# A change to a kernel

A Trainium2 kernel in Tile for eight cores. Each change is traced through the code before it is run; then its result is given, and at the end why.

## The inputs

From the reference program:

~~~python
D_MODEL = 1024
BATCH = 1
SEQ = 512
DEPTH = 2
GRID_W = 64
CTX_LEN = 256
HEAD_DIM = 64
ATTN_DIM = D_MODEL // 2
N_Q_HEADS = ATTN_DIM // HEAD_DIM
N_KV_HEADS = N_Q_HEADS // 4
Q_PER_KV = N_Q_HEADS // N_KV_HEADS
KV_DIM = N_KV_HEADS * HEAD_DIM
GMLP_DIM = D_MODEL - ATTN_DIM
GMLP_GROUP_DIM = 128
N_GMLP_GROUPS = GMLP_DIM // GMLP_GROUP_DIM
CHUNK = 128
MIX_DIM = ATTN_DIM + GMLP_DIM
IN_DIM = ATTN_DIM + 2 * KV_DIM + 2 * GMLP_DIM
FF_DIM = 4 * D_MODEL
Q_BLOCK = 128
ROPE_THETA = 10000.0
EPS = 1e-6
N_MOD = 6
kernel_name = "hybrid_gmlp_gqa_prefix_dit"
_drawn_inputs = setup_float32
def setup_float32(seed: int = 0) -> dict:
    key = jax.random.key(0)
    ks = jax.random.split(key, 17)
    f32 = jnp.float32
    nrm = lambda k, shape, s: (jax.random.normal(k, shape, f32) * s)
    gain = lambda k, shape: 1.0 + 0.02 * jax.random.normal(k, shape, f32)
    return {
        "x": nrm(ks[0], (BATCH, SEQ, D_MODEL), 1.0),
        "c": nrm(ks[1], (BATCH, D_MODEL), 1.0),
        "ctx": nrm(ks[2], (BATCH, CTX_LEN, D_MODEL), 1.0),
        "c_ctx": nrm(ks[3], (D_MODEL,), 1.0),
        "w_mod": nrm(ks[4], (DEPTH, D_MODEL, N_MOD * D_MODEL), D_MODEL ** -0.5),
        "b_mod": nrm(ks[5], (DEPTH, N_MOD * D_MODEL), 0.02),
        "norm1_g": gain(ks[6], (DEPTH, D_MODEL)),
        "w_in": nrm(ks[7], (DEPTH, D_MODEL, IN_DIM), D_MODEL ** -0.5),
        "q_norm_g": gain(ks[8], (DEPTH, HEAD_DIM)),
        "k_norm_g": gain(ks[9], (DEPTH, HEAD_DIM)),
        "gmlp_norm_g": gain(ks[10], (DEPTH, GMLP_DIM)),
        "w_spatial": nrm(ks[11], (DEPTH, N_GMLP_GROUPS, CHUNK, CHUNK), CHUNK ** -0.5),
        "b_spatial": gain(ks[12], (DEPTH, N_GMLP_GROUPS, CHUNK)),
        "w_out": nrm(ks[13], (DEPTH, MIX_DIM, D_MODEL), MIX_DIM ** -0.5),
        "norm2_g": gain(ks[14], (DEPTH, D_MODEL)),
        "w_ff1": nrm(ks[15], (DEPTH, D_MODEL, FF_DIM), D_MODEL ** -0.5),
        "w_ff2": nrm(ks[16], (DEPTH, FF_DIM, D_MODEL), FF_DIM ** -0.5),
    }
def setup_float32(seed=0):
    import zlib
    import numpy as np
    out = dict(_drawn_inputs(seed))
    spreads = {}
    factors = {'ctx': 3.367,
     'norm1_g': 4.145,
     'q_norm_g': 8.0,
     'k_norm_g': 8.0,
     'gmlp_norm_g': 7.095,
     'b_spatial': 7.271,
     'norm2_g': 2.863}
    for name, (base, spread) in spreads.items():
        noise = np.random.default_rng([zlib.crc32(name.encode()), seed]).standard_normal(out[name].shape)
        drawn = base * np.exp(spread * noise) if base else spread * noise
        out[name] = __import__('jax').numpy.asarray(drawn.astype(out[name].dtype))
    for name, factor in factors.items():
        out[name] = (out[name] * factor).astype(out[name].dtype)
    return out
def setup_inputs():
    return {k: jnp.asarray(v).astype(jnp.bfloat16) for k, v in setup_float32(0).items()}
~~~

## The kernel

This version passes the check below. Lines that stand in the diff are not repeated here, as marked.

~~~python
import numpy as np
import concourse.bass as bass
from concourse import mybir
BF = mybir.dt.bfloat16
F32 = mybir.dt.float32
ACTF = mybir.ActivationFunctionType
ALU = mybir.AluOpType
AX = mybir.AxisListType
ALL = ("core_a", "core_b", "hbm")
GROUPS = [list(range(8))]
EPS = 1e-6
def input_shard_spec():
    return {
        "c": (None, ALL),
        "c_ctx": (ALL,),
        "w_mod": (None, ALL, None),
        "w_ff1": (None, None, ALL),
        "w_ff2": (None, ALL, None),
        "w_spatial": (None, ("core_a", "core_b"), None, None),
        "b_spatial": (None, ("core_a", "core_b"), None),
        "gmlp_norm_g": (None, ("core_a", "core_b")),
    }
def rope_table():
    t = np.arange(512)
    inv = 10000.0 ** (-np.arange(16, dtype=np.float32) / 16)
    pos = np.stack([t // 64, t % 64], axis=1).astype(np.float32)
    ang = pos[:, :, None] * inv[None, None, :]
    cos, sin = np.cos(ang), np.sin(ang)
    c = np.stack([cos, cos], axis=2).reshape(512, 64)
    s = np.stack([-sin, sin], axis=2).reshape(512, 64)
# ... lines 31 to 42 stand in the diff
    def ct(name, shape, dt=F32):
        return cp.tile(shape, dt, name=name)
    def wt(tag, shape, dt=F32):
        return wp.tile(shape, dt, name=tag, tag=tag)
    def p1(shape, dt=F32):
# ... lines 48 to 108 stand in the diff
        part(640 + jk * 64, 64, w[:, :, 320:384])
        part(jg * 128, 128, w[:, :, 0:128])
# ... lines 111 to 127 stand in the diff
        S.dma_start(out=tab[:, g, 1], in_=ctab[bass.ds(2 * g + 1 - hs, 1)].rearrange("o p t d -> (o p) t d"))
    gq = ct("gq", [128, 2, 64], BF)
    gk = ct("gk", [128, 2, 64], BF)
    S.dma_start(out=gq[:], in_=ins["q_norm_g"][:, :].unsqueeze(0).broadcast_to([128, 2, 64]))
    S.dma_start(out=gk[:], in_=ins["k_norm_g"][:, :].unsqueeze(0).broadcast_to([128, 2, 64]))
    wsp = ct("wsp", [128, 2, 128], BF)
    S.dma_start(out=wsp[:], in_=ins["w_spatial"][:, :, :, :].rearrange("l o p q -> p (l o) q"))
    bsp = ct("bsp", [128, 2, 128], BF)
# ... lines 136 to 218 stand in the diff
            ss = p1([128, 32])
# ... lines 220 to 274 stand in the diff
            MS = ct(f"MS{l}", [128, 8, 2 if last else 3, 2, 16], BF)
            cidx = {2: 0, 0: 2, 1: 4}
            for g in order:
                Hg = H[0][g][:].rearrange("p r (k t) -> p r k t", k=8)
# ... lines 279 to 360 stand in the diff
                    for lo in range(0, nk * 128, 512):
                        hi = min(lo + 512, nk * 128)
                        T.matmul(ps[:, lo:hi], qT[r, g, :], kT[r, lo // 128:hi // 128, :].rearrange("p c t -> p (c t)"), start=True, stop=True)
                    mx = wt("mx", [128, 1])
# ... lines 365 to 383 stand in the diff
            rx = RX[l][:].rearrange("p (j h) (g t i) -> p j t g h i", h=2, t=2, i=16)
            py = p2([128, 8, 128])
# ... lines 386 to 394 stand in the diff
                V.tensor_tensor(t[:], py[:, :, g * 32:(g + 1) * 32], bk(m[:, 2, :, y]), ALU.mult)
                V.tensor_tensor(X[g][:], X[g][:], t[:], ALU.add)
                norm_send(l, 1, g, 1)
            for g in gs:
# ... lines 399 to 413 stand in the diff
                    for ni in range(2):
                        n = np_ * 2 + ni
                        for k in range(4):
                            T.matmul(pf[:, ni, :], wf2[l][:, k, n * 128:(n + 1) * 128], h1[:, k, :], start=(k == 0), stop=(k == 3))
                    o = FS[:, :, np_ * 2:np_ * 2 + 2, :]
                    i = pf[:].rearrange("p n (s t) -> p s n t", s=8)
                    if np_ % 2:
# ... lines 421 to 434 stand in the diff
                    px = p1([128, 2, 128], BF)
                    for k in range(8):
                        q = k // 2
# ... lines 438 to 445 stand in the diff
~~~

## The check

Each version is built for the chip and then run in the instruction-level simulator with its race detector on. The run must end, and the outputs must be finite and agree with the reference within bounds. A version can fail by a data race, a semaphore race, a deadlock, NaN or inf, wrong values, a read of memory that it has not written, or a refusal by the build. The simulator fills memory that was never written with NaN and refuses most reads of bytes that still belong to an earlier tile. Tile gives a tile its slot at its first write; tiles of one tag take their slots in the order in which the code first writes them, while other ready work may be reordered; a deadlock over slots is found when the kernel is built.

## Change 1, to the kernel above

~~~diff
--- before.py
+++ after.py
@@ -31,12 +31,8 @@
     return np.stack([c, s], axis=1).reshape(4, 128, 2, 64).astype(np.float32)
 def kernel(tc, ins, outs):
     nc = tc.nc
-    V, S, G, T, SY = nc.vector, nc.scalar, nc.gpsimd, nc.tensor, nc.sync
-    const = tc.sbuf_pool(name="const", bufs=1)
-    work = tc.sbuf_pool(name="work", bufs=2)
-    psA = tc.psum_pool(name="psA", bufs=2)
-    psB = tc.psum_pool(name="psB", bufs=4)
-    with const as cp, work as wp, psA as pa, psB as pb:
+    with tc.sbuf_pool(name="const", bufs=1) as cp, tc.sbuf_pool(name="work", bufs=2) as wp, \
+            tc.psum_pool(name="psA", bufs=2) as pa, tc.psum_pool(name="psB", bufs=4) as pb:
         body(tc, nc, ins, outs, cp, wp, pa, pb)
 def body(tc, nc, ins, outs, cp, wp, pa, pb):
     V, S, G, T, SY = nc.vector, nc.scalar, nc.gpsimd, nc.tensor, nc.sync
@@ -48,61 +44,41 @@
         return pb.tile(shape, dt, name="p1", tag="p1")
     def p2(shape, dt=F32):
         return pa.tile(shape, dt, name="p2", tag="p2")
-    I32 = mybir.dt.int32
-    def after(a, *bs):
-        for b_ in bs:
+    def gate(dma, ev):
+        if ev is not None:
             tc.add_manual_dep(
-                a.ins, b_.ins.name,
-                mybir.DependencyInfo(mybir.DependencyClass.NoSync, mybir.DependencyReason.DATA),
-                reason="activation table order")
-    def lnexp_table(*prev):
-        ld = S.preload_act_table_set("natural_log_exp_and_others")
-        after(ld, *prev)
-        return ld
-    def rsqrt_dve(x, shape):
-        y = wt("rq_y", shape)
-        a = wt("rq_a", shape)
-        V.tensor_scalar(y[:].bitcast(I32), x.bitcast(I32), 1, None, ALU.logical_shift_right)
-        V.tensor_scalar(y[:].bitcast(I32), y[:].bitcast(I32), -1.0, float(0x5F1FFFF9), ALU.mult, ALU.add)
-        for c0, c1 in ((-0.703952253, 1.68191391), (-0.5, 1.5), (-0.5, 1.5)):
-            V.scalar_tensor_tensor(a[:], y[:], c0, y[:], ALU.mult, ALU.mult)
-            V.tensor_tensor(a[:], a[:], x, ALU.mult)
-            V.scalar_tensor_tensor(y[:], a[:], c1, y[:], ALU.add, ALU.mult)
-        return y
-    pid_s = nc.sync.partition_id()
-    pid_a = nc.scalar.partition_id()
-    pid_v = nc.vector.partition_id()
-    jg = pid_s // 2
-    jk = pid_s // 4
-    hs = pid_a % 2
-    hv = (pid_v % 2) * 16
-    hw = 16 - hv
+                dma.ins, ev.ins.name,
+                mybir.DependencyInfo(mybir.DependencyClass.Sync, mybir.DependencyReason.DATA),
+                reason="load window")
+    S.preload_act_table_set("natural_log_exp_and_others")
     ctab = nc.inline_tensor(rope_table(), name="rope_tab")
-    ident_d = nc.inline_tensor(np.eye(128, dtype=np.float32), name="ident_tab")
     cc_f = ct("cc_f", [128, 2], BF)
     S.dma_start(out=cc_f[:, 0:1], in_=ins["c"][:, :].rearrange("o p -> p o"))
     S.dma_start(out=cc_f[:, 1:2], in_=ins["c_ctx"][:].unsqueeze(1))
     wmod = [cp.tile([128, 6144], BF, name="wmod0", tag="wmod")]
     SY.dma_start(out=wmod[0][:, 0:2048], in_=ins["w_mod"][0, :, 0:2048])
-    x_tok = ct("x_tok", [96, 1024], BF)
-    xv = ins["x"][:, :, :].rearrange("o (c s i) d -> (o s) c i d", c=4, s=8, i=16)
-    cv = ins["ctx"][:, :, :].rearrange("o (c s i) d -> (o s) c i d", c=2, s=8, i=16)
-    for c in range(4):
-        S.dma_start(out=x_tok[c * 16:(c + 1) * 16, :], in_=xv[bass.ds(pid_a, 1), c].rearrange("o i d -> (o i) d"))
-    for c in range(2):
-        S.dma_start(out=x_tok[64 + c * 16:64 + (c + 1) * 16, :], in_=cv[bass.ds(pid_a, 1), c].rearrange("o i d -> (o i) d"))
-    SY.dma_start(out=wmod[0][:, 2048:6144], in_=ins["w_mod"][0, :, 2048:6144])
     vec = ct("vec", [128, 128], BF)
     S.dma_start(out=vec[0:96, :], in_=ins["b_mod"][:, :].rearrange("l (a p) -> (l a) p", p=128))
     S.dma_start(out=vec[96:112, :], in_=ins["norm1_g"][:, :].rearrange("l (a p) -> (l a) p", p=128))
     S.dma_start(out=vec[112:128, :], in_=ins["norm2_g"][:, :].rearrange("l (a p) -> (l a) p", p=128))
-    ident = ct("ident", [128, 128], BF)
-    G.dma_start(out=ident[:], in_=ident_d[:, :])
+    pid_s = nc.sync.partition_id()
+    x_tok = ct("x_tok", [96, 1024], BF)
+    xv = ins["x"][:, :, :].rearrange("o (c s i) d -> (o s) c i d", c=4, s=8, i=16)
+    cv = ins["ctx"][:, :, :].rearrange("o (c s i) d -> (o s) c i d", c=2, s=8, i=16)
+    for c in range(2):
+        SY.dma_start(out=x_tok[64 + c * 16:64 + (c + 1) * 16, :], in_=cv[bass.ds(pid_s, 1), c].rearrange("o i d -> (o i) d"))
+    for c in range(4):
+        SY.dma_start(out=x_tok[c * 16:(c + 1) * 16, :], in_=xv[bass.ds(pid_s, 1), c].rearrange("o i d -> (o i) d"))
+    jg = pid_s // 2
+    jk = pid_s // 4
+    pid_v = nc.vector.partition_id()
+    hv = (pid_v % 2) * 16
+    hw = 16 - hv
     win, win_u, wout, wf1, wf2 = [], [], [], [], []
     wi = ins["w_in"]
-    def load_in(l):
+    def load_in(l, ev=None):
         def part(col, n, dst):
-            SY.dma_start(out=dst, in_=wi[l].rearrange("(k p) n -> p k n", p=128)[:, :, bass.ds(col, n)])
+            gate(SY.dma_start(out=dst, in_=wi[l].rearrange("(k p) n -> p k n", p=128)[:, :, bass.ds(col, n)]), ev)
         w = ct(f"win{l}", [128, 8, 384], BF)
         u = ct(f"wu{l}", [128, 8, 128], BF)
         part(512 + jk * 64, 64, w[:, :, 256:320])
@@ -111,17 +87,27 @@
         part(1280 + jg * 128, 128, w[:, :, 128:256])
         part(768 + jg * 128, 128, u[:])
         win.append(w); win_u.append(u)
-    def load_out(l):
+    def load_out(l, ev=None):
         w = cp.tile([128, 8, 1024], BF, name=f"wout{l}", tag="wout")
-        SY.dma_start(out=w[:], in_=ins["w_out"][l].rearrange("(k p) n -> p k n", p=128))
+        src = ins["w_out"][l].rearrange("(k p) n -> p k n", p=128)
+        for h in range(2):
+            gate(SY.dma_start(out=w[:, 4 * h:4 * h + 4], in_=src[:, 4 * h:4 * h + 4]), ev)
         wout.append(w)
-    def load_ff(l):
+    def load_f1(l, ev=None):
         a = ct(f"wf1_{l}", [128, 8, 512], BF)
-        SY.dma_start(out=a[:], in_=ins["w_ff1"][l].rearrange("(k p) n -> p k n", p=128))
+        gate(SY.dma_start(out=a[:], in_=ins["w_ff1"][l].rearrange("(k p) n -> p k n", p=128)), ev)
+        wf1.append(a)
+    def load_f2(l, ev=None):
         c = ct(f"wf2_{l}", [128, 4, 1024], BF)
-        SY.dma_start(out=c[:], in_=ins["w_ff2"][l].rearrange("(k p) n -> p k n", p=128))
-        wf1.append(a); wf2.append(c)
+        gate(SY.dma_start(out=c[:], in_=ins["w_ff2"][l].rearrange("(k p) n -> p k n", p=128)), ev)
+        wf2.append(c)
+    def load_mod1(ev):
+        w = cp.tile([128, 6144], BF, name="wmod1", tag="wmod")
+        gate(SY.dma_start(out=w[:], in_=ins["w_mod"][1]), ev)
+        wmod.append(w)
     load_in(0)
+    pid_a = nc.scalar.partition_id()
+    hs = pid_a % 2
     tab = ct("tab", [128, 2, 2, 2, 64])
     for g in range(2):
         S.dma_start(out=tab[:, g, 0], in_=ctab[bass.ds(hs + 2 * g, 1)].rearrange("o p t d -> (o p) t d"))
@@ -136,83 +122,74 @@
     S.dma_start(out=bsp[:], in_=ins["b_spatial"][:, :, :].rearrange("l o p -> o l p").broadcast_to([128, 2, 128]))
     gng_r = ct("gng_r", [2, 128], BF)
     S.dma_start(out=gng_r[:], in_=ins["gmlp_norm_g"][:, :])
-    load_out(0)
-    load_ff(0)
-    load_in(1)
-    load_ff(1)
+    ident = ct("ident", [128, 128], BF)
+    G.memset(ident[:], 1.0)
+    G.affine_select(out=ident[:], in_=ident[:], compare_op=ALU.is_equal, fill=0.0, base=0,
+                    pattern=[[-1, 128]], channel_multiplier=1)
     ones = ct("ones", [128, 128], BF)
     V.memset(ones[:], 1.0 / 1024)
-    RM = [ct(f"RM{l}", [128, 8, 96]) for l in range(2)]
+    RM = [ct("RM0a", [128, 8, 32]), ct("RM0b", [128, 8, 64]), ct("RM1", [128, 8, 96])]
     H = [[ct(f"H{b}_{g}", [128, 8, 256], BF) for g in range(3)] for b in range(2)]
     RX = [ct(f"RX{l}", [128, 8, 96 if l == 0 else 64], BF) for l in range(2)]
-    RF = [[ct(f"RF_{g}", [128, 8, 256], BF) for g in range(3)]] * 2
-    RO = [ct(f"RO{g}", [128, 8, 256], BF) for g in range(2)]
-    shared = [t[:] for t in RM + H[0] + H[1] + RX + RF[0] + RO]
-    nsem = 40
-    with tc.collective(replica_groups=GROUPS, shared_outs=shared, sems=nsem) as cc:
+    RF = [ct(f"RF_{g}", [128, 8, 256], BF) for g in range(3)]
+    shared = [t[:] for t in RM + H[0] + H[1] + RX + RF]
+    with tc.collective(replica_groups=GROUPS, shared_outs=shared, sems=32) as cc:
         sems = iter(cc.sems)
-        def ag(dst, src, pat="R p f -> S p R f"):
+        def send(dst, src, **kw):
             s = next(sems)
-            inc = cc.remote_dma_broadcast_einops(dst, src, remote_sem=s, repeat=pat)
+            inc = cc.remote_dma_broadcast_einops(dst, src, remote_sem=s, **kw)
             cc.wait_inc(s, inc, acquire=[dst])
-        def a2a(dst, src, pat="R p S f -> S p R f"):
-            s = next(sems)
-            inc = cc.remote_dma_broadcast_einops(dst, src, remote_sem=s, rearrange=pat)
-            cc.wait_inc(s, inc, acquire=[dst])
-        tabs = [lnexp_table()]
-        lnexps, gelus = [], []
+        def ag(dst, src):
+            send(dst, src, repeat="R p f -> S p R f")
+        def a2a(dst, src):
+            send(dst, src, rearrange="R p S f -> S p R f")
         cf = ct("cf", [128, 2])
         th = ct("th", [128, 2])
         V.tensor_copy(cf[:], cc_f[:])
         V.tensor_scalar(th[:], cf[:], -1.0, 80.0, ALU.mult, ALU.min)
-        a = S.activation(th[:], th[:], ACTF.Exp)
-        after(a, tabs[-1])
-        lnexps.append(a)
+        S.activation(th[:], th[:], ACTF.Exp)
         V.tensor_scalar(th[:], th[:], 1.0, None, ALU.add)
         V.reciprocal(th[:], th[:])
         V.tensor_tensor(cf[:], cf[:], th[:], ALU.mult)
         sc = ct("sc", [128, 4], BF)
         V.tensor_copy(sc[:, 0:2], cf[:])
         V.tensor_tensor(sc[:, 2:4], cf[:], sc[:, 0:2], ALU.subtract)
-        pv = p1([128, 128], BF)
-        T.transpose(pv[:], vec[:], ident[:])
         vecT = ct("vecT", [128, 128])
-        V.tensor_copy(vecT[:], pv[:])
-        pg = p1([128, 2], BF)
-        T.transpose(pg[:], gng_r[:], ident[0:2, 0:2])
         gng = ct("gng", [128, 2])
-        V.tensor_copy(gng[:], pg[:])
-        M = []
-        def mod_send(l):
-            ps = p1([128, 48, 4])
-            for f in range(48):
-                T.matmul(ps[:, f, :], wmod[l][:, f * 128:(f + 1) * 128], sc[:], start=True, stop=True)
-            mp = ct(f"mp{l}", [128, 96])
+        M = [ct(f"M{l}", [128, 6, 8, 2]) for l in range(2)]
+        A = [ct(f"A{l}", [128, 2, 8, 2]) for l in range(2)]
+        def mod_send(l, f0, f1, rm):
+            n = f1 - f0
+            ps = p1([128, n, 4])
+            for f in range(f0, f1):
+                T.matmul(ps[:, f - f0, :], wmod[l][:, f * 128:(f + 1) * 128], sc[:], start=True, stop=True)
+            mp = ct(f"mp{l}_{f0}", [128, 2 * n])
             V.tensor_reduce(mp[:].rearrange("p (f y) -> p f y", y=2), ps[:].rearrange("p f (x y) -> p f y x", x=2), AX.X, ALU.add)
-            ag(RM[l][:], mp[:])
-        def mod_recv(l):
-            m = ct(f"M{l}", [128, 6, 8, 2])
-            mf = m[:].rearrange("p a k y -> p (a k y)")
-            V.tensor_reduce(mf, RM[l][:].rearrange("p r f -> p f r"), AX.X, ALU.add)
-            m2 = m[:].rearrange("p a k y -> p (a k) y")
-            V.tensor_tensor(m2, m2, vecT[:, l * 48:(l + 1) * 48].unsqueeze(2).broadcast_to([128, 48, 2]), ALU.add)
-            A = ct(f"A{l}", [128, 2, 8, 2])
-            for n in range(2):
+            ag(rm[:], mp[:])
+        def mod_recv(l, f0, f1, rm, norms):
+            m = M[l]
+            mf = m[:].rearrange("p a k y -> p (a k y)")[:, 2 * f0:2 * f1]
+            V.tensor_reduce(mf, rm[:].rearrange("p r f -> p f r"), AX.X, ALU.add)
+            m2 = m[:].rearrange("p a k y -> p (a k) y")[:, f0:f1]
+            V.tensor_tensor(m2, m2, vecT[:, l * 48 + f0:l * 48 + f1].unsqueeze(2).broadcast_to([128, f1 - f0, 2]), ALU.add)
+            for n in norms:
                 gcol = vecT[:, 96 + n * 16 + l * 8:96 + n * 16 + l * 8 + 8]
-                V.tensor_scalar(A[:, n], m[:, 1 + 3 * n], 1.0, None, ALU.add)
-                V.tensor_tensor(A[:, n], A[:, n], gcol.unsqueeze(2).broadcast_to([128, 8, 2]), ALU.mult)
-            M.append((m, A))
-        mod_send(0)
-        wmod.append(cp.tile([128, 6144], BF, name="wmod1", tag="wmod"))
-        SY.dma_start(out=wmod[1][:], in_=ins["w_mod"][1])
+                V.scalar_tensor_tensor(A[l][:, n], m[:, 1 + 3 * n], 1.0, gcol.unsqueeze(2).broadcast_to([128, 8, 2]), ALU.add, ALU.mult)
+        mod_send(0, 0, 16, RM[0])
         X = [ct(f"X{g}", [128, 8, 32]) for g in range(3)]
         px = p1([128, 8, 96], BF)
         for k in range(8):
             T.transpose(px[:, k, :], x_tok[:, k * 128:(k + 1) * 128], ident[0:96, 0:96])
-        for g in range(3):
+        for g in (2, 0, 1):
             V.tensor_copy(X[g][:], px[:, :, g * 32:(g + 1) * 32])
+        pv = p1([128, 128], BF)
+        T.transpose(pv[:], vec[:], ident[:])
+        V.tensor_copy(vecT[:], pv[:])
         def bk(a):
             return a.unsqueeze(2).broadcast_to([128, 8, 32])
+        def ln_exp(dst, src, scale):
+            S.activation(dst, src, ACTF.Ln, bias=EPS, scale=scale)
+            S.activation(dst, dst, ACTF.Exp, scale=-0.5)
         def rstd_of(g):
             sq = wt("sq", [128, 8, 32], BF)
             S.activation(sq[:], X[g][:], ACTF.Square)
@@ -220,55 +197,54 @@
             for k in range(8):
                 T.matmul(ss[:], ones[:], sq[:, k, :], start=(k == 0), stop=(k == 7))
             rs = wt("rs", [128, 32])
-            a = S.activation(rs[:], ss[:], ACTF.Ln, bias=EPS)
-            after(a, tabs[-1])
-            b_ = S.activation(rs[:], rs[:], ACTF.Exp, scale=-0.5)
-            after(b_, tabs[-1])
-            lnexps.append(b_)
+            ln_exp(rs[:], ss[:], 1.0)
             return rs
-        def norm_send(l, n, g, hb):
-            m, A = M[l]
+        def norm_send(l, n, g, hb, rs=None):
             y = 1 if g == 2 else 0
-            rs = rstd_of(g)
+            rs = rs or rstd_of(g)
             t = wt("nt", [128, 8, 32])
-            V.tensor_tensor(t[:], X[g][:], bk(A[:, n, :, y]), ALU.mult)
+            V.tensor_tensor(t[:], X[g][:], bk(A[l][:, n, :, y]), ALU.mult)
             V.tensor_tensor(t[:], t[:], rs[:].unsqueeze(1).broadcast_to([128, 8, 32]), ALU.mult)
             hs_ = wt("hsend", [128, 8, 32], BF)
-            V.tensor_tensor(hs_[:], t[:], bk(m[:, 3 * n, :, y]), ALU.add)
+            V.tensor_tensor(hs_[:], t[:], bk(M[l][:, 3 * n, :, y]), ALU.add)
             ag(H[hb][g][:], hs_[:].rearrange("p k t -> p (k t)"))
         TC, TS = [], []
-        def swp(ap):
-            return ap.rearrange("p (a b f) -> p a b f", a=2, b=2)
-        for l in range(2):
+        def tables(l):
             tcl = ct(f"TC{l}", [128, 3, 4, 64])
             tsl = ct(f"TS{l}", [128, 2, 4, 64])
-            gqs = ct(f"gqs{l}", [128, 64])
-            G.tensor_scalar(gqs[:], gq[:, l], 0.125, None, ALU.mult)
-            for e in range(4):
-                gsrc = gqs[:] if e < 2 else gk[:, l]
-                G.tensor_copy(tcl[:, 2, e], gsrc)
-                for g in range(2):
-                    tb = tab[:, g, max(e - 2, 0)]
-                    G.tensor_tensor(tcl[:, g, e], tb[:, 0], gsrc, ALU.mult)
-                    o, s_, gg = swp(tsl[:, g, e]), swp(tb[:, 1]), swp(gsrc)
-                    for b in range(2):
-                        G.tensor_tensor(o[:, :, b], s_[:, :, b], gg[:, :, 1 - b], ALU.mult)
+            gs = wt("gains", [128, 2, 64])
+            gw = wt("gains_sw", [128, 2, 64])
+            V.tensor_scalar(gs[:, 0], gq[:, l], 0.125, None, ALU.mult)
+            V.tensor_copy(gs[:, 1], gk[:, l])
+            a, b = (t[:].rearrange("p e (a b f) -> p (e a) b f", a=2, b=2) for t in (gs, gw))
+            for h in range(2):
+                V.tensor_copy(b[:, :, h], a[:, :, 1 - h])
+            for e in range(2):
+                V.tensor_copy(tcl[:, 2, 2 * e:2 * e + 2], gs[:, e].unsqueeze(1).broadcast_to([128, 2, 64]))
+                for dst, gg, t in ((tcl, gs, 0), (tsl, gw, 1)):
+                    src = tab[:, :, :, t] if e else tab[:, :, 0, t].unsqueeze(2).broadcast_to([128, 2, 2, 64])
+                    V.tensor_tensor(dst[:, 0:2, 2 * e:2 * e + 2], src,
+                                    gg[:, e].unsqueeze(1).unsqueeze(1).broadcast_to([128, 2, 2, 64]), ALU.mult)
             TC.append(tcl); TS.append(tsl)
         wsT = ct("wsT", [128, 2, 128], BF)
-        for l in range(2):
-            pw = p1([128, 128], BF)
-            T.transpose(pw[:], wsp[:, l, :], ident[:])
-            V.tensor_copy(wsT[:, l, :], pw[:])
-        mod_recv(0)
+        mod_recv(0, 0, 16, RM[0], [0])
+        win_ev = []
         for l in range(2):
             last = l == 1
-            m, A = M[l]
+            m = M[l]
             order = [2, 0, 1]
             qgroups = [0, 1] if last else [2, 0, 1]
-            for g in order:
-                norm_send(l, 0, g, 0)
             if l == 0:
-                mod_send(1)
+                for g in order:
+                    norm_send(0, 0, g, 0)
+                tables(0)
+                for ll in range(2):
+                    pw = p1([128, 128], BF)
+                    T.transpose(pw[:], wsp[:, ll, :], ident[:])
+                    V.tensor_copy(wsT[:, ll, :], pw[:])
+                pg = p1([128, 2], BF)
+                T.transpose(pg[:], gng_r[:], ident[0:2, 0:2])
+                V.tensor_copy(gng[:], pg[:])
             kT = ct(f"kT{l}", [128, 6, 128], BF)
             Vt = ct(f"V{l}", [128, 6, 64], BF)
             qT = ct(f"qT{l}", [128, 3, 128], BF)
@@ -279,82 +255,86 @@
                 hasq = g in qgroups
                 HP = wt("HP", [128, 2, 8, 128], BF)
                 for e, off in ((0, hv), (1, hw)):
-                    V.tensor_copy(HP[:, e].rearrange("p k (r t) -> p r k t", r=8), Hg[:, :, :, bass.ds(off, 16)])
-                pz = [p1([128, 384]) for _ in range(2)]
+                    ev = V.tensor_copy(HP[:, e].rearrange("p k (r t) -> p r k t", r=8), Hg[:, :, :, bass.ds(off, 16)])
+                if l == 0 and g == order[-1]:
+                    gate(SY.dma_start(out=wmod[0][:, 2048:6144], in_=ins["w_mod"][0, :, 2048:6144]), ev)
+                    load_out(0); load_f1(0); load_f2(0)
+                pz = p2([128, 2, 512])
+                pkv = pz[:, 0, 0:256].rearrange("p (e c) -> p e c", e=2)
+                pq, pgu = pz[:, 1, 0:128], pz[:, 1, 128:384]
                 for e in range(2):
-                    lo = 0 if hasq and e == 0 else 256
                     for k in range(8):
-                        T.matmul(pz[e][:, lo:], HP[:, e, k, :], win[l][:, k, lo:], start=(k == 0), stop=(k == 7))
+                        T.matmul(pkv[:, e, :], HP[:, e, k, :], win[l][:, k, 256:384], start=(k == 0), stop=(k == 7))
+                    if hasq and e == 0:
+                        for k in range(8):
+                            T.matmul(pz[:, 1, 0:256], HP[:, 0, k, :], win[l][:, k, 0:256], start=(k == 0), stop=(k == 7))
+                if hasq:
+                    for k in range(8):
+                        T.matmul(pz[:, 1, 256:384], win_u[l][:, k, :], HP[:, 0, k, :], start=(k == 0), stop=(k == 7))
+                q0 = 0 if hasq else 2
                 z = wt("z", [128, 4, 64])
-                for e in range(2):
-                    S.copy(z[:, 2 + e, :], pz[e][:, 256:320])
-                    V.tensor_copy(Vt[:, cidx[g] + e, :], pz[e][:, 320:384])
+                rs = wt("rsk", [128, 4])
+                junk = wt("junk", [128, 64], BF)
+                S.copy(z[:, 2:4, :], pkv[:, :, 0:64])
                 if hasq:
-                    S.copy(z[:, 0:2, :], pz[0][:, 0:128].rearrange("p (h d) -> p h d", h=2))
-                    pu = p1([128, 128])
-                    for k in range(8):
-                        T.matmul(pu[:], win_u[l][:, k, :], HP[:, 0, k, :], start=(k == 0), stop=(k == 7))
-                q0 = 0 if hasq else 2
-                nq = 4 - q0
-                sq = wt("sqk", [128, 4, 64])
-                S.activation(sq[:, q0:], z[:, q0:], ACTF.Square)
-                rs = wt("rsk", [128, 4])
-                V.tensor_reduce(rs[:, q0:], sq[:, q0:], AX.X, ALU.add)
-                V.tensor_scalar(rs[:, q0:], rs[:, q0:], 1.0 / 64, EPS, ALU.mult, ALU.add)
-                if q0:
-                    V.memset(rs[:, 0:q0], 1.0)
-                rs = rsqrt_dve(rs[:], [128, 4])
+                    S.copy(z[:, 0:2, :], pq.rearrange("p (h d) -> p h d", h=2))
+                for e in range(q0, 4):
+                    src = pkv[:, e - 2, 0:64] if e >= 2 else pq[:, e * 64:(e + 1) * 64]
+                    S.activation(junk[:], src, ACTF.Square, accum_out=rs[:, e:e + 1])
+                ln_exp(rs[:, q0:], rs[:, q0:], 1.0 / 64)
+                S.copy(Vt[:, cidx[g]:cidx[g] + 2, :], pkv[:, :, 64:128])
                 t1 = wt("t1", [128, 4, 64])
                 V.tensor_tensor(t1[:, q0:], z[:, q0:], TC[l][:, g, q0:], ALU.mult)
                 if g != 2:
-                    t2 = wt("sqk", [128, 4, 64])
+                    t2 = wt("t2", [128, 4, 64])
                     zz = z[:, q0:].rearrange("p e (a b f) -> p (e a) b f", a=2, b=2)
                     to = t2[:, q0:].rearrange("p e (a b f) -> p (e a) b f", a=2, b=2)
                     tt = TS[l][:, g, q0:].rearrange("p e (a b f) -> p (e a) b f", a=2, b=2)
                     for b in range(2):
-                        V.tensor_tensor(to[:, :, b], zz[:, :, 1 - b], tt[:, :, b], ALU.mult)
+                        G.tensor_tensor(to[:, :, b], zz[:, :, 1 - b], tt[:, :, b], ALU.mult)
                     V.tensor_tensor(t1[:, q0:], t1[:, q0:], t2[:, q0:], ALU.add)
                 qk = wt("qk", [128, 6, 64], BF)
-                if hasq:
-                    V.tensor_tensor(qk[:, 0:2], t1[:, 0:2], rs[:, 0:2].unsqueeze(2).broadcast_to([128, 2, 64]), ALU.mult)
                 V.tensor_tensor(
                     qk[:, 2:6].rearrange("p (e u) d -> p e u d", u=2),
                     t1[:, 2:4].unsqueeze(2).broadcast_to([128, 2, 2, 64]),
                     rs[:, 2:4].unsqueeze(2).unsqueeze(3).broadcast_to([128, 2, 2, 64]), ALU.mult)
+                if hasq:
+                    V.tensor_tensor(qk[:, 0:2], t1[:, 0:2], rs[:, 0:2].unsqueeze(2).broadcast_to([128, 2, 64]), ALU.mult)
                 pt = p1([128, 3, 128], BF)
                 for e in range(0 if hasq else 1, 3):
                     T.transpose(pt[:, e, :], qk[:, 2 * e:2 * e + 2, :].rearrange("p e d -> p (e d)"), ident[:])
+                V.tensor_copy(kT[:, cidx[g]:cidx[g] + 2, :], pt[:, 1:3, :])
                 if hasq:
                     V.tensor_copy(qT[:, g, :], pt[:, 0, :])
-                V.tensor_copy(kT[:, cidx[g]:cidx[g] + 2, :], pt[:, 1:3, :])
                 if hasq:
-                    gg = wt("gg", [128, 128])
-                    ga = S.activation(gg[:], pz[0][:, 128:256], ACTF.Gelu_apprx_tanh)
-                    uT = wt("uT", [128, 128])
-                    gb = S.activation(uT[:], pu[:], ACTF.Gelu_apprx_tanh)
-                    after(ga, *lnexps)
-                    after(gb, *lnexps)
-                    gelus += [ga, gb]
+                    sg = wt("sg", [128, 256])
+                    S.activation(sg[:], pgu, ACTF.Square)
+                    V.scalar_tensor_tensor(sg[:], sg[:], 1.0 / 0.044715, pgu, ALU.add, ALU.mult)
+                    V.tensor_scalar(sg[:], sg[:], -1100.0, None, ALU.max)
+                    S.activation(sg[:], sg[:], ACTF.Exp, scale=-2.0 * 0.7978845608028654 * 0.044715)
+                    gu = wt("gu", [128, 2, 128])
+                    V.tensor_scalar(sg[:], sg[:], 1.0, None, ALU.add)
+                    V.reciprocal(sg[:], sg[:])
+                    V.tensor_tensor(gu[:].rearrange("p a f -> p (a f)"), sg[:], pgu, ALU.mult)
                     st = wt("st", [128, 6])
-                    V.bn_stats(st[:], gg[:])
+                    V.bn_stats(st[:], gu[:, 0])
                     mv = wt("mv", [128, 2])
                     V.bn_aggr(mv[:], st[:])
-                    V.tensor_scalar(mv[:, 1:2], mv[:, 1:2], EPS, None, ALU.add)
-                    ry = rsqrt_dve(mv[:, 1:2], [128, 1])
+                    ln_exp(mv[:, 1:2], mv[:, 1:2], 1.0)
                     gn = wt("gn", [128, 128], BF)
-                    V.tensor_scalar(gn[:], gg[:], mv[:, 0:1], ry[:], ALU.subtract, ALU.mult)
+                    G.tensor_scalar(gn[:], gu[:, 0], mv[:, 0:1], mv[:, 1:2], ALU.subtract, ALU.mult)
                     pm = p1([128, 128])
                     T.matmul(pm[:], gn[:], wsT[:, l, :], start=True, stop=True)
                     tm = wt("tm", [128, 128])
                     V.scalar_tensor_tensor(tm[:], pm[:], gng[:, l:l + 1], bsp[:, l, :], ALU.mult, ALU.add)
-                    V.tensor_tensor(MS[:, :, g, 1, :], tm[:].rearrange("p (s i) -> p s i", s=8), uT[:].rearrange("p (s i) -> p s i", s=8), ALU.mult)
+                    G.tensor_tensor(MS[:, :, g, 1, :], tm[:].rearrange("p (s i) -> p s i", s=8), gu[:, 1].rearrange("p (s i) -> p s i", s=8), ALU.mult)
             if l == 0:
-                mod_recv(1)
-            tabs.append(lnexp_table(*gelus))
-            gelus.clear(); lnexps.clear()
+                mod_send(0, 16, 48, RM[1])
+                mod_recv(0, 16, 48, RM[1], [1])
+                tables(1)
             for g in qgroups:
                 nk = 2 if g == 2 else 6
-                po = [p1([128, 128]) for _ in range(2)]
+                o = wt("o", [128, 2, 64], BF)
                 for hd in range(2):
                     r = slice(hd * 64, hd * 64 + 64)
                     ps = p2([128, 1024])
@@ -365,19 +345,20 @@
                     V.tensor_reduce(mx[:], ps[:, 0:nk * 128], AX.X, ALU.max, negate=True)
                     P = wt("P", [128, 6, 128], BF)
                     sm = wt("sm", [128, 1])
-                    ex = S.activation(P[:, 0:nk].rearrange("p c t -> p (c t)"), ps[:, 0:nk * 128], ACTF.Exp, bias=mx[:], accum_out=sm[:])
-                    after(ex, tabs[-1])
-                    lnexps.append(ex)
+                    S.activation(P[:, 0:nk].rearrange("p c t -> p (c t)"), ps[:, 0:nk * 128], ACTF.Exp, bias=mx[:], accum_out=sm[:])
                     V.reciprocal(sm[:], sm[:])
-                    V.tensor_scalar(P[:, 0:nk], P[:, 0:nk], sm[:], None, ALU.mult)
                     ptp = p1([128, 6, 128], BF)
                     for c in range(nk):
                         T.transpose(ptp[:, c, :], P[:, c, :], ident[:])
                     PT = wt("PT", [128, 6, 128], BF)
                     V.tensor_copy(PT[:, 0:nk], ptp[:, 0:nk])
+                    po = p1([128, 64])
                     for c in range(nk):
-                        T.matmul(po[hd][r, :], Vt[:, c, :], PT[:, c, :], start=(c == 0), stop=(c == nk - 1))
-                    S.copy(MS[r, :, g, 0, :], po[hd][r, :].rearrange("p (s i) -> p s i", s=8))
+                        T.matmul(po[:], PT[:, c, :], Vt[:, c, :], start=(c == 0), stop=(c == nk - 1))
+                    S.activation(o[:, hd], po[:], ACTF.Copy, scale=sm[:])
+                pot = p1([128, 128], BF)
+                T.transpose(pot[:], o[:].rearrange("p h d -> p (h d)"), ident[:])
+                S.copy(MS[:, :, g, 0, :], pot[:].rearrange("p (s i) -> p s i", s=8))
             ng = 2 if last else 3
             nt = ng * 32
             a2a(RX[l][:], MS[:].rearrange("p s g t i -> p s (g t i)"))
@@ -386,9 +367,7 @@
             for n in range(8):
                 for kt in range(8):
                     T.matmul(py[:, n, 0:nt], wout[l][:, kt, n * 128:(n + 1) * 128], rx[:, kt % 4, kt // 4], start=(kt == 0), stop=(kt == 7))
-            gs = [0, 1] if last else [0, 1, 2]
-            if not last:
-                load_out(1)
+            gs = [0, 1] if last else [2, 0, 1]
             for g in gs:
                 y = 1 if g == 2 else 0
                 t = wt("yt", [128, 8, 32])
@@ -399,15 +378,15 @@
                 y = 1 if g == 2 else 0
                 Hg = H[1][g][:].rearrange("p r (k t) -> p r k t", k=8)
                 h1 = wt("h1", [128, 4, 256], BF)
-                for mp in range(2):
-                    pf = p1([128, 2, 256])
-                    for mi in range(2):
-                        for k in range(8):
-                            c0 = (mp * 2 + mi) * 128
-                            T.matmul(pf[:, mi, :], wf1[l][:, k, c0:c0 + 128], Hg[:, :, k, :], start=(k == 0), stop=(k == 7))
-                    rl = wt("rl", [128, 2, 256], BF)
-                    S.activation(rl[:], pf[:], ACTF.Relu)
-                    V.tensor_tensor(h1[:, mp * 2:mp * 2 + 2, :], rl[:], rl[:], ALU.mult)
+                pf = p2([128, 4, 256])
+                for mi in range(4):
+                    for k in range(8):
+                        ev = T.matmul(pf[:, mi, :], wf1[l][:, k, mi * 128:(mi + 1) * 128], Hg[:, :, k, :], start=(k == 0), stop=(k == 7))
+                if not last and g == gs[0]:
+                    load_mod1(ev); load_in(1); load_f1(1); load_out(1); load_f2(1)
+                rl = wt("rl", [128, 4, 256], BF)
+                S.activation(rl[:], pf[:], ACTF.Relu)
+                V.tensor_tensor(h1[:], rl[:], rl[:], ALU.mult)
                 FS = wt("FS", [128, 8, 8, 32], BF)
                 for np_ in range(4):
                     pf = p1([128, 2, 256])
@@ -421,14 +400,18 @@
                         S.copy(o, i)
                     else:
                         V.tensor_copy(o, i)
-                a2a(RF[l][g][:], FS[:].rearrange("p s n t -> p s (n t)"))
+                a2a(RF[g][:], FS[:].rearrange("p s n t -> p s (n t)"))
+                if not last and g == gs[0]:
+                    mod_send(1, 0, 48, RM[2])
+                    mod_recv(1, 0, 48, RM[2], [0, 1])
                 pr = p1([128, 8, 32])
                 for r in range(8):
-                    T.matmul(pr[:].rearrange("p n t -> p (n t)"), ident[:], RF[l][g][:, r, :], start=(r == 0), stop=(r == 7))
+                    T.matmul(pr[:].rearrange("p n t -> p (n t)"), ident[:], RF[g][:, r, :], start=(r == 0), stop=(r == 7))
                 t = wt("yt", [128, 8, 32])
                 V.tensor_tensor(t[:], pr[:], bk(m[:, 5, :, y]), ALU.mult)
                 if not last:
                     V.tensor_tensor(X[g][:], X[g][:], t[:], ALU.add)
+                    norm_send(1, 0, g, 0)
                 else:
                     xb = wt("xb", [128, 8, 32], BF)
                     V.tensor_tensor(xb[:], X[g][:], t[:], ALU.add)
@@ -438,8 +421,9 @@
                         T.transpose(px[q * 32:(q + 1) * 32, k % 2, :], xb[:, k, :], ident[:])
                     xo = wt("xo", [128, 256], BF)
                     V.tensor_copy(xo[:], px[:].rearrange("p a f -> p (a f)"))
-                    ag(RO[g][:], xo[:])
+                    ag(H[0][g][:], xo[:])
                     ov = outs[0][:, :, :].rearrange("o (c s i) (q f) -> o c q i s f", c=4, s=8, i=16, q=4)
                     for e in range(2):
                         for q in range(4):
-                            SY.dma_start(out=ov[0, 2 * g + e, q], in_=RO[g][q * 32 + e * 16:q * 32 + (e + 1) * 16])
+                            eng = SY if q % 2 else S
+                            eng.dma_start(out=ov[0, 2 * g + e, q], in_=H[0][g][q * 32 + e * 16:q * 32 + (e + 1) * 16])
~~~

### Trace

1. The hunks, in diff order.
- Setup: pools open inline. `after`, `lnexp_table` and `rsqrt_dve` go. `gate` adds a Sync edge from a DMA to an event. One `preload_act_table_set` remains.
- Loads: `wmod0` columns 0:2048 come first, `x_tok` moves to SY, `load_out`/`load_f1`/`load_f2`/`load_mod1` are issued later, and `ident` comes from `affine_select`.
- Exchange: `RM` becomes three tiles, `RO` is replaced by `H[0]`, and `sems=32` replaces 40.
- Modulation: `mod_send`/`mod_recv` take f ranges. `tables(l)` builds TC and TS on the vector engine.
- In-projection: one p2 tile `pz` of two banks. Norms use Ln/Exp, GELU uses Exp, and some work moves to gpsimd.
- Attention: `po` is [tokens, 64], scaled by `sm`, and transposed through `pot`.
- Feed-forward: `pf` is a two-bank p2 tile. Group order is [2, 0, 1] in layer 0, and the layer 1 norm is sent inside the loop. Output goes through `H[0]`.

2. Is `sems=32` enough? RM takes 3, layer 0 H[0] 3, RX 1, H[1] 3, RF 3, layer 1 H[0] 3, RX 1, H[1] 2, RF 2 and output 2. That is 23 of 32, and each `next(sems)` is used by one send.

3. Is `wmod0` read before it is written? `mod_send(0, 0, 16, RM[0])` reads columns 0 to 2047, which the first DMA wrote. Columns 2048:6144 are loaded at g=1, the last of `order`, behind the HP copy. `mod_send(0, 16, 48, RM[1])` comes after that loop and reads columns 2048 to 6143. `wmod1` has tag `wmod` in a one-buffer pool. Its first write is in the feed-forward of g=2, after those matmuls, so the slot is released by earlier work. `mod_send(1, ...)` follows `load_mod1` in the code. No cycle.

4. Modulation shapes. n=16 gives `mp` 32 columns into `RM0a` [128,8,32]; n=32 gives 64 into `RM0b`; n=48 gives 96 into `RM1`. Rows f 0..15 are a=0,1, exactly what `norm_send(0, 0, ...)` needs (`M[:,0]`, and `A[:,0]` from `m[:,1]`). The middle call fills a=2..5 and `A[0][:,1]` before `m[:, 2]` is used. `vecT` is written before the first `mod_recv`. For layer 1, `mod_recv(1, 0, 48, RM[2], [0, 1])` stands before the first `norm_send(1, 0, g, 0)`, at g=2.

5. `H[0][g]` is written three times by remote cores. Can the third write overtake this core's layer 1 HP read? A peer sends `xo` only after RF from all cores. That follows H[1], which follows `py`, which needs RX[1] from every core. This core's RX[1] send reads MS, which needs attention over all six `kT` chunks, hence both HP copies of all three groups. The semaphore chain therefore covers every HP read. The second write follows RF[g], behind RX[0] and the layer 0 HP reads in the same way.

6. RF[g] in layer 1: a peer sends it after H[1][g] from this core, whose X[g] already includes the `pr` matmuls on the old RF[g]. H[1][g] in layer 1 follows RX[1], which follows H[0][g], which follows RF[g] sent from FS, which follows the old H[1][g] reads. Both chains close.

7. PSUM: do groups in one bank spoil each other? `pz` [128,2,512] fp32 is 4 KiB per partition, two banks. Bank 0 runs `pkv` e=0 for k=0..7 to its stop, then e=1. Bank 1 runs columns 0:256 to stop, then 256:384. The Trainium skill's PSUM page says `first_mm` clears bits over the whole bank but not data, so a finished group keeps its values. `pf` [128,4,256] likewise has two sequential groups per bank. Pools: two p2 tiles of two banks plus four p1 banks make eight. The largest p1, [128,2,256] fp32, is exactly 2 KiB.

8. In-projection reads. For layer 1, g=2, `hasq` is false and q0=2: only bank 0 is written, and only `pkv` is read. `rs`, `z` and `t1` are sliced from 2; the transposes start at e=1; `pt[:, 1:3]` alone is copied. When `hasq`, all four `rs` columns come from `accum_out`. Nothing unwritten is read. `ln_exp(..., 1.0/64)` gives (sum/64+EPS)^-0.5, as the removed pair did.

9. Does gpsimd touch PSUM? Its compute operands are `ident`, `z`, `tt`, `t2`, `gu`, `mv`, `gn`, `tm` and MS, all SBUF. The PSUM page bars it from PSUM, and none is reached. The `scalar_tensor_tensor` on `sg` and `pgu` has a single PSUM input.

10. GELU: x·sigmoid(2c(x+0.044715x³)). `sg` is (x²+1/0.044715)·x and the Exp scale is -2c·0.044715 = -0.07135. The clamp at -1100 gives exponent 78.5, finite in fp32; the reciprocal is about 1e-34 and still normal. Halves: `gu[:,0]` is columns 128:256 (tokens by feature) and `gu[:,1]` is the `win_u` product (feature by tokens), matching the former `gg` and `uT`.

11. Tables. For e=1, `tab[:, :, :, t]` is [128, g, half, 64]; entries 2 and 3 take halves 0 and 1, as `max(e - 2, 0)` did. For e=0, half 0 is broadcast over entries 0 and 1. `gw` swaps the b axis, equal to `gg[:, :, 1 - b]`. `tcl[:, 2]` gets the plain gains. `tables(0)` precedes its readers, and `tables(1)` precedes layer 1.

12. Attention: `po = PT.T @ Vt` is [128 queries, 64]. `sm` is per query and so per partition, valid as an ACTIVATE scale pointer. `o` [128, 2·64] transposed puts head hd on partitions 64hd.., the rows formerly written at `MS[r, ...]`. Both halves of `o` are written before `pot`.

13. Tags and slots. p1 order per group is ptp, po, ptp, po, pot; each frees on its own copy, so four slots suffice. `load_out(1)` on tag `wout` is issued after all layer 0 `py` matmuls. On the SY queue, the gated loads wait only on earlier work, the HP copy or the first `pf` matmuls among it. Weights needed before those points are issued ahead of them.

14. Activation tables: only Ln, Exp, Square, Copy and Relu are used. The skill's ScalarE page names a set with both exp and ln, with cheap functions as filler in every set. No Gelu remains, so the removed ordering edges have nothing to guard.

15. Space: RO frees 8 KiB. New work tiles (`sg`, `gu`, wider `rl`, `gains`, `o`, `junk`, less `gg`, `uT` and `rq_*`) add about 7 KiB over two buffers. There is no net growth.

16. Is `ident` right? The fill applies where p - j is not 0, leaving the diagonal at 1. Its gpsimd writes precede every transpose.

17. Forecast: no fault found. The riskiest new access is the remote output write into `H[0][g]`, closed by the dependency of `a2a(RX[l][:], MS...)` on every HP copy. The remaining doubt is builder acceptance of the Sync manual edges on DMAs.

Verdict before the run: it passes the check (chance of passing: 82 in 100).

### Result

The version passed the check.

## Why change 1 passed

A near version produced NaN or inf:

~~~text
concourse.bass_interp.WorkerFailure: Worker process crashed during simulation: 1 (exit code 1), 2 (exit code 1), 3 (exit code 1), 4 (exit code 1), 5 (exit code 1), 6 (exit code 1), 7 (exit code 1), 8 (exit code 1)
Worker 1 raised bass_rust.NonfiniteError: dt.float32@sg_382_set:[[256, 128], [1, 256]]_acted has 604 nonfinite elements, 1.84326171875%
(The other workers' errors are in this exception's `raised`, and on stderr.)
~~~

From that version to this one:

~~~diff
--- before.py
+++ after.py
@@ -311,7 +311,8 @@
                     S.activation(sg[:], pgu, ACTF.Square)
                     V.scalar_tensor_tensor(sg[:], sg[:], 1.0 / 0.044715, pgu, ALU.add, ALU.mult)
+                    V.tensor_scalar(sg[:], sg[:], -1100.0, None, ALU.max)
                     S.activation(sg[:], sg[:], ACTF.Exp, scale=-2.0 * 0.7978845608028654 * 0.044715)
                     gu = wt("gu", [128, 2, 128])
-                    V.tensor_scalar(sg[:], sg[:], 1e30, 1.0, ALU.min, ALU.add)
+                    V.tensor_scalar(sg[:], sg[:], 1.0, None, ALU.add)
                     V.reciprocal(sg[:], sg[:])
                     V.tensor_tensor(gu[:].rearrange("p a f -> p (a f)"), sg[:], pgu, ALU.mult)
~~~

The easiest place to break was the hand-written GELU that replaces `ACTF.Gelu_apprx_tanh`: x divided by 1 + exp(-2c(x + 0.044715x³)), with the exponential formed explicitly. For large negative x the cubic makes the exponent large and positive, and fp32 exp overflows. The line that keeps it finite is `V.tensor_scalar(sg[:], sg[:], -1100.0, None, ALU.max)`, placed before the Exp. Its scale is -2.0 * 0.7978845608028654 * 0.044715, about -0.07135, so the exponent is at most about 78.5, below the fp32 limit near 88.7. The reciprocal is then about 1e-34, and the product with `pgu` is finite and close to zero.

The near version clamped after the Exp, with `V.tensor_scalar(sg[:], sg[:], 1e30, 1.0, ALU.min, ALU.add)`. That would have removed the infinity one instruction later, but the message names `sg`, with the access pattern [[256, 128], [1, 256]] (128 partitions of 256 elements) and the suffix `_acted` and 604 nonfinite elements: 604 of 32768 is 1.843%. So, by the message, the simulator checks the activation's own output, and that activation is the Exp: the only other one that writes `sg`, the Square, is the same in both versions, and only the clamp differs. Inputs reach that range: `sg` below about -1243 needs x near -10.

On a chip. No chip run of this version is shown, and a pass in the simulator leaves that open.

The trace in hindsight. Step 10 decided it: it computed the exponent bound of 78.5 from the -1100 clamp, and the near version's message shows that bound is needed.

False in a detail: step 5 has `H[0][g]` "written three times by remote cores". That holds for g=0 and g=1; `H[0][2]` is written twice, because the output is sent only for `gs = [0, 1]`. The ordering argument is unaffected.

Step 15's "about 7 KiB over two buffers" names the tiles without their sizes; the printed shapes give about 6.7 KiB, so it holds.

The result settles step 17's doubt about the builder accepting Sync manual edges on DMAs, and the slot order of step 13.

To carry over. When a built-in activation is replaced by an explicit exponential, compute the largest exponent its inputs can reach and check that the clamp stands before the Exp; a clamp on the result comes after the nonfinite check has already fired.
